# A change to a kernel

A Trainium2 kernel in Tile. Each change is traced through the code before it is run; then its result is given, and at the end why.

## The inputs

From the reference program:

~~~python
D_MODEL = 2048
BATCH = 1
SEQ = 256
DEPTH = 2
GRID_W = 64
MLA_HEADS = 8
Q_LORA = 512
KV_LORA = 512
QK_NOPE = 128
QK_ROPE = 64
V_HEAD = 128
ROPE_THETA = 10000.0
Q_BLOCK = 128
NA_HEADS = 8
NA_HEAD_DIM = 128
NA_KH = 8
NA_KW = 16
D_FF = 4 * D_MODEL
EPS = 1e-6
MLA_W = MLA_HEADS * V_HEAD
NA_W = NA_HEADS * NA_HEAD_DIM
IN_WIDTHS = (Q_LORA, KV_LORA, QK_ROPE, NA_W, NA_W, NA_W, D_MODEL, D_MODEL)
IN_SPLITS = tuple(int(v) for v in np.cumsum(IN_WIDTHS)[:-1])
IN_TOTAL = int(sum(IN_WIDTHS))
kernel_name = "hybrid_mla_natten_sqrelu_encoder"
_drawn_inputs = setup_inputs
def setup_inputs(seed: int = 0) -> dict:
    key = jax.random.key(seed)
    ks = jax.random.split(key, 16)
    f32 = jnp.float32
    def w(k, shape, fan_in):
        return jax.random.normal(k, shape, f32) * fan_in ** -0.5
    def gain(k, shape):
        return 1.0 + 0.01 * jax.random.normal(k, shape, f32)
    return {
        "x": jax.random.normal(ks[0], (BATCH, SEQ, D_MODEL), f32),
        "norm_mix": gain(ks[1], (DEPTH, D_MODEL)),
        "w_in": w(ks[2], (DEPTH, D_MODEL, IN_TOTAL), D_MODEL),
        "norm_qa": gain(ks[3], (DEPTH, Q_LORA)),
        "w_uq": w(ks[4], (DEPTH, Q_LORA, MLA_HEADS * (QK_NOPE + QK_ROPE)), Q_LORA),
        "norm_kva": gain(ks[5], (DEPTH, KV_LORA)),
        "w_ukv": w(ks[6], (DEPTH, KV_LORA, MLA_HEADS * (QK_NOPE + V_HEAD)), KV_LORA),
        "rpb": 0.02 * jax.random.normal(ks[7], (DEPTH, NA_HEADS, 2 * NA_KH - 1, 2 * NA_KW - 1), f32),
        "w_o_mla": w(ks[8], (DEPTH, MLA_W, D_MODEL), MLA_W),
        "w_o_na": w(ks[9], (DEPTH, NA_W, D_MODEL), NA_W),
        "w_out": w(ks[10], (DEPTH, D_MODEL, D_MODEL), D_MODEL),
        "norm_mlp": gain(ks[11], (DEPTH, D_MODEL)),
        "w_ff1": w(ks[12], (DEPTH, D_MODEL, D_FF), D_MODEL),
        "w_ff2": w(ks[13], (DEPTH, D_FF, D_MODEL), D_FF),
        "norm_final": gain(ks[14], (D_MODEL,)),
    }
def setup_inputs(seed=0):
    import zlib
    import numpy as np
    out = dict(_drawn_inputs(seed))
    spreads = {}
    factors = {'norm_mix': 8.0,
     'norm_qa': 8.0,
     'norm_kva': 8.0,
     'rpb': 8.0,
     'norm_mlp': 4.886,
     'norm_final': 5.589}
    for name, (base, spread) in spreads.items():
        noise = np.random.default_rng([zlib.crc32(name.encode()), seed]).standard_normal(out[name].shape)
        drawn = base * np.exp(spread * noise) if base else spread * noise
        out[name] = __import__('jax').numpy.asarray(drawn.astype(out[name].dtype))
    for name, factor in factors.items():
        out[name] = (out[name] * factor).astype(out[name].dtype)
    return out
~~~

## The kernel

This version passes the check below.

~~~python
from contextlib import ExitStack
import concourse.bass as bass
import concourse.tile as tile
from concourse import mybir
from concourse.masks import make_identity
from concourse._compat import with_exitstack
F32 = mybir.dt.float32
F32R = mybir.dt.float32r
AF = mybir.ActivationFunctionType
ALU = mybir.AluOpType
AX = mybir.AxisListType
P = 128
S = 256
D = 2048
DEPTH = 2
LORA = 512
HEADS = 8
NOPE, ROPE, VD = 128, 64, 128
GRID_W = 64
NA_KH, NA_KW = 8, 16
EPS = 1e-6
NEG = -1.0e30
RPB_W = 2 * NA_KW - 1
NC = D // P
C_Q, C_KV, C_KPE, C_QN, C_KN, C_VN, C_GA, C_GB = 0, 512, 1024, 1088, 2112, 3136, 4160, 6208
MLA_SCALE = float((NOPE + ROPE) ** -0.5)
NA_SCALE = float(128 ** -0.5)
G_MIX, G_MLP, G_QA, G_KVA, G_ALL = 0, 2 * NC, 4 * NC, 4 * NC + 8, 4 * NC + 16
NSLOT, SMALL, RBUFS, HBUFS = 52, 8, 3, 4
FIRST, SECOND = (3, 5), (2, 4, 6)
MIXED, MERGED = (1, 2, 3), (1, 2, 3)
ORDER = [0, 4, 1, 5, 2, 6, 3, 7]
SPACING, LAG1, LAG2 = 6, 13, 3
@with_exitstack
def trunk(ctx: ExitStack, tc: tile.TileContext, x, w_in, w_uq, w_ukv, rpb, w_o_mla, w_o_na,
          w_out, w_ff1, w_ff2, gains, gain_fin, cos, sin, turns, halves, mask, out):
    nc = tc.nc
    const = ctx.enter_context(tc.tile_pool(name="const", bufs=1))
    slots = ctx.enter_context(tc.tile_pool(name="slots", bufs=NSLOT))
    keep = ctx.enter_context(tc.tile_pool(name="keep", bufs=2))
    raws = ctx.enter_context(tc.tile_pool(name="raws", bufs=RBUFS))
    psum = ctx.enter_context(tc.tile_pool(name="psum", bufs=8, space=bass.MemoryType.PSUM))
    tmp = wpool = spool = None
    hbufs, smalls, strips = HBUFS, SMALL, False
    def bank():
        return psum.tile([P, 512], F32, tag="bank", name="bank", bufs=8)
    abank = bank
    def pair():
        return slots.tile([P, 512], F32R, tag="slot", name="pair")
    def wide():
        return slots.tile([P, 512], F32, tag="slot", name="wide")
    def small():
        return tmp.tile([P, S], F32, tag="small", name="small", bufs=smalls)
    keep.tile([P, 48], F32, name="phase", bufs=1)
    ident = const.tile([P, P], F32, name="ident")
    make_identity(nc, ident)
    ones = const.tile([P, P], F32, name="ones")
    nc.gpsimd.memset(ones, 1.0)
    mhalf = const.tile([P, 2], F32, name="mhalf")
    nc.gpsimd.memset(mhalf, -0.5)
    g_sb = const.tile([P, G_ALL], F32, name="g_sb")
    nc.scalar.dma_start(g_sb, gains)
    cos_sb = const.tile([P, S], F32, name="cos_sb")
    sin_sb = const.tile([P, S], F32, name="sin_sb")
    turn = const.tile([P, P], F32, name="turn")
    half = const.tile([P, 2], F32, name="half")
    mask_sb = const.tile([P, GRID_W], F32, name="mask_sb")
    def tables():
        for sb, src in ((mask_sb, mask), (cos_sb, cos), (sin_sb, sin), (turn, turns), (half, halves)):
            nc.sync.dma_start(sb, src)
    xt = [const.tile([P, D], F32, name=f"xt{t}") for t in range(2)]
    pending, queued, clock = [], [], [0, -100]
    def tick():
        clock[0] += 1
        for i, (ready, gen) in enumerate(pending):
            if ready <= clock[0]:
                advance(i)
                return
        if queued and clock[0] - clock[1] >= SPACING:
            clock[1] = clock[0]
            pending.append((clock[0], queued.pop(0)))
            advance(len(pending) - 1)
    def advance(i):
        gen = pending[i][1]
        lag = next(gen, None)
        if lag is None:
            pending.pop(i)
        else:
            pending[i] = (clock[0] + lag, gen)
    def drain():
        while pending or queued:
            if pending:
                clock[0] = max(clock[0], pending[0][0])
            tick()
    def start(gen, lag):
        pending.append((clock[0] + lag, gen))
    def have(acts, k):
        while acts[k] is None:
            advance(min(range(len(pending)), key=lambda i: pending[i][0]))
        return acts[k]
    def split(dst, src, scale=1.0):
        nc.scalar.activation(dst[:, :S], src, AF.Copy, scale=scale)
        if isinstance(scale, float) and scale == 1.0:
            nc.vector.tensor_tensor(dst[:, S:], src, dst[:, :S].bitcast(F32), op=ALU.subtract)
        else:
            nc.vector.scalar_tensor_tensor(dst[:, S:], src, scale, dst[:, :S].bitcast(F32),
                                           op0=ALU.mult, op1=ALU.subtract)
    def parts(src):
        hi, lo = (wpool.tile([P, 2048 if strips else 1024], F32R, tag=tag, name=tag,
                             bufs=3 if strips else hbufs)[:, :src.shape[-1]] for tag in ("hi", "lo"))
        nc.scalar.copy(hi, src)
        nc.vector.tensor_tensor(lo, src, hi.bitcast(F32), op=ALU.subtract)
        return hi, lo
    def weights(w, nk, c0, n, before=None):
        step = 2 if before else 4
        for k0 in range(0, nk, 2):
            if before:
                before(k0)
            if k0 % step == 0:
                raw = raws.tile([P, 2048], F32, tag="raw", name="raw", bufs=RBUFS)
                raw = raw[:, :step * n].rearrange("p (k n) -> p k n", n=n)
                nc.sync.dma_start(raw, w[k0 * P:(k0 + step) * P, c0:c0 + n].rearrange("(k p) n -> p k n", p=P))
                if strips:
                    his, los = (t.rearrange("p (k n) -> p k n", n=n) for t in parts(raw.rearrange("p k n -> p (k n)")))
            if strips:
                yield k0, his[:, k0 % 4:k0 % 4 + 2], los[:, k0 % 4:k0 % 4 + 2]
                continue
            hi = wpool.tile([P, 1024], F32R, tag="hi", name="hi", bufs=hbufs)
            lo = wpool.tile([P, 1024], F32R, tag="lo", name="lo", bufs=hbufs)
            hi, lo = (t[:, :2 * n].rearrange("p (k n) -> p k n", n=n) for t in (hi, lo))
            src = raw[:, k0 % step:k0 % step + 2]
            nc.scalar.copy(hi, src)
            nc.vector.tensor_tensor(lo, src, hi.bitcast(F32), op=ALU.subtract)
            yield k0, hi, lo
    def weights_twice(w, nk, c0, n):
        raw = raws.tile([P, 2048], F32, tag="raw", name="raw", bufs=RBUFS)
        raw = raw[:, :nk * n].rearrange("p (k n) -> p k n", n=n)
        nc.sync.dma_start(raw, w[:nk * P, c0:c0 + n].rearrange("(k p) n -> p k n", p=P))
        for k0 in range(0, nk, 8):
            hi = wpool.tile([P, 1024], F32R, tag="hi", name="hi", bufs=hbufs)
            lo = wpool.tile([P, 1024], F32R, tag="lo", name="lo", bufs=hbufs)
            hi, lo = (t.rearrange("p (k e n) -> p k e n", e=2, n=n) for t in (hi, lo))
            src = raw[:, k0:k0 + 8]
            for e in range(2):
                nc.scalar.copy(hi[:, :, e], src)
                nc.vector.tensor_tensor(lo[:, :, e], src, hi[:, :, e].bitcast(F32), op=ALU.subtract)
            hi, lo = (t.rearrange("p k e n -> p k (e n)") for t in (hi, lo))
            yield k0, hi, lo
    def mm_b(ps, wh, wl, a, first, last):
        nc.tensor.matmul(ps, wh, a, start=first, stop=False)
        nc.tensor.matmul(ps[:, :S], wl, a[:, :S], start=False, stop=last)
    def sides(a, t):
        if isinstance(a, list):
            return a[0][t], a[1][t]
        return a[:, t * P:(t + 1) * P], a[:, S + t * P:S + (t + 1) * P]
    def mm_a(ps, a, t, wh, wl, first, last):
        ah, al = sides(a, t)
        nc.tensor.matmul(ps, ah, wh, start=first, stop=False)
        nc.tensor.matmul(ps, ah, wl, start=False, stop=False)
        nc.tensor.matmul(ps, al, wh, start=False, stop=last)
    def group_a(ps, acts, k0, nk, wh, wl):
        for t in range(2):
            for k in range(2):
                for i, a in enumerate(sides(have(acts, k0 + k), t)):
                    nc.tensor.matmul(ps[t], a, wh[:, k], start=k0 + k + i == 0, stop=False)
            tick()
        for t in range(2):
            for k in range(2):
                nc.tensor.matmul(ps[t], sides(have(acts, k0 + k), t)[0], wl[:, k], start=False, stop=k0 + k == nk - 1)
        tick()
    def mm_3(ps, ah, al, bh, bl, first, last):
        nc.tensor.matmul(ps, ah, bh, start=first, stop=False)
        nc.tensor.matmul(ps, ah, bl, start=False, stop=False)
        nc.tensor.matmul(ps, al, bh, start=False, stop=last)
    def whole(ps):
        h = small()
        nc.scalar.copy(h, ps[:, S:])
        t = small()
        nc.vector.tensor_tensor(t, ps[:, :S], h, op=ALU.add)
        return t
    def gemm_a(w, c0, acts, evac):
        nk = len(acts)
        ps = [bank() for _ in range(2)]
        for k0, wh, wl in weights(w, nk, c0, 512):
            group_a(ps, acts, k0, nk, wh, wl)
        for t in range(2):
            evac(t, ps[t])
    def gemm_b(w, c0, acts, evac, before=None, ahead=None):
        nk = len(acts)
        ps = [bank() for _ in range(4)]
        for k0, wh, wl in weights(w, nk, c0, 512, before):
            for m in range(4):
                for k in range(2):
                    nc.tensor.matmul(ps[m], wh[:, k, m * P:(m + 1) * P], have(acts, k0 + k), start=k0 + k == 0, stop=False)
                tick()
            for m in range(4):
                for k in range(2):
                    nc.tensor.matmul(ps[m][:, :S], wl[:, k, m * P:(m + 1) * P], have(acts, k0 + k)[:, :S],
                                     start=False, stop=k0 + k == nk - 1)
        if ahead:
            ahead()
        for m in range(4):
            evac(m, ps[m])
    def rows_of(col):
        dg = [keep.tile([P, P], F32, tag="diag", name="diag", bufs=4) for _ in range(2)]
        for t in range(2):
            nc.vector.tensor_scalar_mul(dg[t], ident, col[:, t:t + 1])
        yield 8
        pb = abank()
        for t in range(2):
            nc.tensor.matmul(pb[:, t * P:(t + 1) * P], ones, dg[t], start=True, stop=True)
        row = keep.tile([P, S], F32, tag="rrow", name="rrow", bufs=4)
        nc.vector.tensor_copy(row, pb[:, :S])
        return row
    def root(v, width, name):
        nc.vector.tensor_scalar(v, v, 1.0 / width, EPS, op0=ALU.mult, op1=ALU.add)
        col = keep.tile([P, 2], F32, tag="rcol", name=name, bufs=6)
        nc.gpsimd.tensor_tensor(col, v, mhalf, op=ALU.pow)
        return col
    class Norm:
        def __init__(self, width):
            self.width, self.acc = width, None
        def add(self, t):
            if self.acc is None:
                self.acc = tmp.tile([P, S], F32, tag="acc", name="acc", bufs=2)
                nc.scalar.activation(self.acc, t, AF.Square)
                return
            sq = small()
            nc.scalar.activation(sq, t, AF.Square)
            nc.vector.tensor_tensor(self.acc, self.acc, sq, op=ALU.add)
        def scales(self):
            ps = abank()
            for t in range(2):
                nc.tensor.matmul(ps[:, 2 * t:2 * t + 2], self.acc[:, t * P:(t + 1) * P], ones[:, :2],
                                 start=True, stop=True)
            v = keep.tile([P, 2], F32, tag="var", name="var", bufs=2)
            nc.vector.tensor_copy(v, ps[:, 0:4:2])
            self.col = root(v, self.width, "col")
            self.row = yield from rows_of(self.col)
    class RowNorm:
        def __init__(self):
            self.sums = keep.tile([P, 2, 4], F32, tag="sums", name="sums", bufs=2)
        def add(self, t, c4):
            junk = keep.tile([P, 512], mybir.dt.bfloat16, tag="junk", name="junk", bufs=1)
            nc.scalar.activation(junk, xt[t][:, c4 * 512:(c4 + 1) * 512], AF.Square,
                                 accum_out=self.sums[:, t, c4:c4 + 1])
        def scale(self):
            v = keep.tile([P, 2], F32, tag="var", name="var", bufs=2)
            nc.vector.tensor_reduce(v, self.sums, axis=AX.X, op=ALU.add)
            self.col = root(v, D, "col")
        def scales(self):
            self.scale()
            self.half = keep.tile([P, 2], F32, tag="rcol", name="half", bufs=6)
            nc.vector.tensor_scalar_mul(self.half, self.col, 0.5)
            self.row = yield from rows_of(self.col)
    def sums_of(f):
        s = wide()
        a11, a21, a12, a22 = (f[:, i * P:(i + 1) * P] for i in range(4))
        s1, s2, s3, s4 = (s[:, i * P:(i + 1) * P] for i in range(4))
        nc.vector.tensor_tensor(s1, a21, a22, op=ALU.add)
        nc.vector.tensor_tensor(s2, s1, a11, op=ALU.subtract)
        nc.vector.tensor_tensor(s4, a12, s2, op=ALU.subtract)
        nc.vector.tensor_tensor(s3, a21, a11, op=ALU.subtract)
        return s
    def forms(blocks, pairs, sums):
        for j in pairs:
            s = sums_of(blocks[j])
            h, lw = pair(), pair()
            nc.scalar.copy(h, s)
            nc.vector.tensor_tensor(lw, s, h.bitcast(F32), op=ALU.subtract)
            sums[j] = h, lw
            yield 6
    def blocks(acts, sums, pairs):
        def get(j):
            a = [have(acts, 2 * j + i) for i in range(2)]
            hi, lo = ([x[:, o + t * P:o + (t + 1) * P] for x in a for t in range(2)] for o in (0, S))
            if j in pairs:
                for v, x in zip((hi, lo), have(sums, j)):
                    v += [x[:, i * P:(i + 1) * P] for i in range(4)]
            return hi, lo
        return get
    def turned_pair(src, c, dst, j, strassen, take):
        tp = abank()
        for i in range(2):
            for t in range(2):
                nc.tensor.transpose(tp[:, (2 * i + t) * P:(2 * i + t + 1) * P],
                                    src(t)[:, (2 * c + i) * P:(2 * c + i + 1) * P], ident)
        f = [wide()]
        take(f[0], tp)
        if strassen:
            f.append(sums_of(f[0]))
        hi, lo = [], []
        for src in f:
            h, lw = pair(), pair()
            nc.scalar.copy(h, src)
            nc.vector.tensor_tensor(lw, src, h.bitcast(F32), op=ALU.subtract)
            hi += [h[:, i * P:(i + 1) * P] for i in range(4)]
            lo += [lw[:, i * P:(i + 1) * P] for i in range(4)]
        dst[j] = hi, lo
        return
        yield
    def gemm_s(w, c0, get, order, pairs, evac):
        b, count, total = {}, {}, {i: 0 for i in range(1, 9)}
        for j in order:
            for i in (range(1, 8) if j in pairs else (2, 3, 4, 8)):
                total[i] += 3 if j in pairs else 6
        def mm(i, x, y):
            if i not in b:
                b[i], count[i] = bank(), 0
            count[i] += 1
            nc.tensor.matmul(b[i], x, y, start=count[i] == 1, stop=count[i] == total[i])
        def products(*todo):
            for n, (i, ah, al, wh, wl) in enumerate(todo):
                mm(i, ah, wh)
                mm(i, al, wh)
                if n % 2:
                    tick()
            for i, ah, al, wh, wl in todo:
                mm(i, ah, wl)
        def cut(src):
            out, step = [], 2048 if strips else 1024
            for c in range(0, src.shape[-1], step):
                hi, lo = parts(src[:, c:min(c + step, src.shape[-1])])
                out += [(hi[:, i:i + 512], lo[:, i:i + 512]) for i in range(0, hi.shape[-1], 512)]
            return out
        first = next(j for j in order if j in pairs)
        for j in order:
            raw = raws.tile([P, 2048], F32, tag="raw", name="raw", bufs=RBUFS)
            nc.sync.dma_start(raw.rearrange("p (k n) -> p k n", n=1024),
                              w[2 * j * P:(2 * j + 2) * P, c0:c0 + 1024].rearrange("(k p) n -> p k n", p=P))
            if j not in pairs:
                ws = cut(raw)
                ah, al = get(j)
                products(*((i, ah[2 * k + t], al[2 * k + t], *ws[2 * k + side])
                           for k in range(2) for i, t, side in ((2, 0, 1), (3, 0, 0), (4, 1, 1), (8, 1, 0))))
                continue
            if j == first:
                drain()
            if strips:
                whole_ts = spool.tile([P, 2048], F32, tag="sums", name="sums", bufs=1)
                ts = whole_ts[:, :1024], whole_ts[:, 1024:]
            else:
                ts = [tmp.tile([P, 1024], F32, tag="pp", name="sums", bufs=2) for _ in range(2)]
            t1, t3, t2, t4 = (s[:, i:i + 512] for s in ts for i in range(0, 1024, 512))
            nc.vector.tensor_tensor(ts[0].rearrange("p (a n) -> p a n", a=2),
                                    raw[:, :512].rearrange("p (a n) -> p a n", a=1).to_broadcast([P, 2, 512]),
                                    raw[:, 512:1536].rearrange("p (a n) -> p a n", a=2), op=ALU.subtract)
            nc.vector.tensor_tensor(t2, raw[:, 1024:1536], t1, op=ALU.subtract)
            nc.vector.tensor_tensor(t4, raw[:, 1536:], t2, op=ALU.subtract)
            w11, w22, w21 = cut(raw[:, 512:])
            w1, w3, w2, w4 = cut(whole_ts) if strips else cut(ts[0]) + cut(ts[1])
            (a11, _, a12, a22, s1, s2, s3, s4), (l11, _, l12, l22, r1, r2, r3, r4) = get(j)
            products((1, a11, l11, *w11), (2, a12, l12, *w21), (3, s4, r4, *w22), (5, s1, r1, *w1),
                     (7, s3, r3, *w3), (6, s2, r2, *w2), (4, a22, l22, *w4))
        r11, r22, r12, r21 = (wide() for _ in range(4))
        add = lambda o, a, c: nc.vector.tensor_tensor(o, a, c, op=ALU.add)
        nc.scalar.copy(r11, b[1])
        add(r22, r11, b[6])
        add(r12, r22, b[5])
        add(r21, r22, b[7])
        add(r22, r21, b[5])
        add(r12, r12, b[3])
        add(r11, r11, b[2])
        add(r22, r22, b[8])
        add(r21, r21, b[4])
        evac({(0, 1): r11, (0, 0): r12, (1, 1): r21, (1, 0): r22})
    def turned(src, c4, dst, scale, sums, pairs):
        for c in range(0, 4, 2):
            tp = abank()
            for i in range(2):
                for t in range(2):
                    nc.tensor.transpose(tp[:, (2 * i + t) * P:(2 * i + t + 1) * P],
                                        src(t)[:, (c + i) * P:(c + i + 1) * P], ident)
            j = 2 * c4 + c // 2
            if j in pairs:
                f = wide()
                for i in range(2):
                    nc.scalar.activation(f[:, i * S:(i + 1) * S], tp[:, i * S:(i + 1) * S], AF.Copy,
                                         scale=scale(2 * j + i))
            for i in range(2):
                a = pair()
                if j in pairs:
                    split(a, f[:, i * S:(i + 1) * S])
                else:
                    split(a, tp[:, i * S:(i + 1) * S], scale(2 * j + i))
                dst[2 * j + i] = a
            if j in pairs:
                sums[j] = f
            yield 1
    def turned_x(c4, dst, g0, sums):
        return turned(lambda t: xt[t][:, c4 * 512:(c4 + 1) * 512], c4, dst,
                      lambda c: g_sb[:, g0 + c:g0 + c + 1], sums, MIXED)
    def normed(norm, src, g):
        a = pair()
        split(a, src, g_sb[:, g:g + 1])
        norm.add(src)
        return a
    def rope(t, put):
        pr = abank()[:, :S]
        nc.tensor.matmul(pr, turn, t, start=True, stop=True)
        u = small()
        nc.vector.tensor_tensor(u, pr, sin_sb, op=ALU.mult)
        nc.vector.tensor_tensor(t, t, cos_sb, op=ALU.mult)
        nc.vector.tensor_tensor(t, t, u, op=ALU.add)
        put(t)
        return
        yield
    def softmax_pv(s, scale, vt, j, put):
        nmx = tmp.tile([P, 2], F32, tag="nmx", name="nmx", bufs=4)
        nc.vector.tensor_reduce(nmx, s, axis=AX.X, op=ALU.max, negate=True)
        if scale != 1.0:
            nms = tmp.tile([P, 2], F32, tag="nmx", name="nms", bufs=4)
            nc.vector.tensor_scalar_mul(nms, nmx, scale)
            nmx = nms
        p = tmp.tile([P, 2, S], F32, tag="sp", name="p", bufs=3)
        sm = tmp.tile([P, 2], F32, tag="sm", name="sm", bufs=4)
        for b in range(2):
            nc.scalar.activation(p[:, b], s[:, b], AF.Exp, bias=nmx[:, b:b + 1], scale=scale,
                                 accum_out=sm[:, b:b + 1])
        inv = tmp.tile([P, 2], F32, tag="inv", name="inv", bufs=4)
        nc.vector.reciprocal(inv, sm)
        for b in range(2):
            nc.vector.tensor_scalar_mul(p[:, b], p[:, b], inv[:, b:b + 1])
        yield LAG1
        pt = abank().rearrange("p (k q) -> p k q", k=2)
        for k in range(2):
            for b in range(2):
                nc.tensor.transpose(pt[:, k, b * P:(b + 1) * P], p[:, b, k * P:(k + 1) * P], ident)
        pp = tmp.tile([P, 2, 512], F32R, tag="pp", name="pp", bufs=2)
        nc.scalar.copy(pp[:, :, :S], pt)
        nc.vector.tensor_tensor(pp[:, :, S:], pt, pp[:, :, :S].bitcast(F32), op=ALU.subtract)
        yield LAG2
        po = abank()[:, :S]
        js = slice(j * P, (j + 1) * P)
        for k in range(2):
            mm_3(po, vt[k][0][:, js], vt[k][1][:, js], pp[:, k, :S], pp[:, k, S:], k == 0, k == 1)
        o = pair()
        split(o, po)
        put(o)
    def values(ps, col, t):
        vh = slots.tile([P, 512], F32R, tag="slot", name="vh")
        vl = slots.tile([P, 512], F32R, tag="slot", name="vl")
        nc.scalar.activation(vh, ps, AF.Copy, scale=col[:, t:t + 1])
        nc.vector.scalar_tensor_tensor(vl, ps, col[:, t:t + 1], vh.bitcast(F32),
                                       op0=ALU.mult, op1=ALU.subtract)
        return vh, vl
    def to_pair(norm, dst):
        def evac(m, ps):
            t = whole(ps)
            nc.vector.tensor_tensor(t, t, norm.row, op=ALU.mult)
            dst[m] = pair()
            split(dst[m], t)
        return evac
    def na_head(l, h, q, k, vt, put):
        mb = tmp.tile([P, 6, GRID_W], F32, tag="mb", name="mb", bufs=2)
        for e in range(2):
            src = rpb[l, h, 5 - e]
            nc.gpsimd.dma_start(
                mb[e * 64:(e + 1) * 64],
                bass.AP(tensor=src.tensor, offset=src.offset + 15,
                        ap=[[RPB_W - 1, GRID_W], [GRID_W * RPB_W, 6], [1, GRID_W]]))
        nc.gpsimd.tensor_tensor(mb, mb, mask_sb.rearrange("p (o k) -> p o k", o=1).to_broadcast(
            [P, 6, GRID_W]), op=ALU.add)
        ps_s = abank().rearrange("p (b k) -> p b k", b=2)
        for b in range(2):
            mm_3(ps_s[:, b], q[:, b * P:(b + 1) * P], q[:, S + b * P:S + (b + 1) * P],
                 k[:, :S], k[:, S:], True, True)
        s = tmp.tile([P, 2, S], F32, tag="sp", name="s", bufs=3)
        for b in range(2):
            nc.vector.scalar_tensor_tensor(
                s[:, b], ps_s[:, b], NA_SCALE, mb[:, 2 - 2 * b:6 - 2 * b].rearrange("p i k -> p (i k)"),
                op0=ALU.mult, op1=ALU.add)
        yield from softmax_pv(s, 1.0, vt, h % 4, put)
    def mla_head(h, qn, qr, kn, ke, vt, put):
        ps_s = abank().rearrange("p (b k) -> p b k", b=2)
        for b in range(2):
            bs, ls = slice(b * P, (b + 1) * P), slice(S + b * P, S + (b + 1) * P)
            mm_3(ps_s[:, b], qn[:, bs], qn[:, ls], kn[:, :S], kn[:, S:], True, False)
            mm_3(ps_s[:, b], qr[0][:, bs], qr[0][:, ls], ke[:, :S], ke[:, S:], False, True)
        yield from softmax_pv(ps_s, MLA_SCALE, vt, h % 2, put)
    def key_pe(ke):
        def put(t):
            for e in range(2):
                ke[e] = pair()
                split(ke[e], t, half[:, e:e + 1])
        return put
    def query_pe(qr):
        def put(t):
            qr[0] = pair()
            split(qr[0], t)
        return put
    def setter(dst, h):
        def put(o):
            dst[h] = o
        return put
    norm = RowNorm()
    xg, xf4 = [None] * NC, [None] * (NC // 2)
    def load(c4):
        for t in range(2):
            nc.sync.dma_start(xt[t][:, c4 * 512:(c4 + 1) * 512], x[t * P:(t + 1) * P, c4 * 512:(c4 + 1) * 512])
    def enter(k0):
        if k0 == 0:
            load(0)
        if 2 <= k0 <= 6:
            load(k0 // 2)
        if k0 % 4 == 0:
            enter.gen = turned_x(k0 // 4, xg, G_MIX, xf4)
        next(enter.gen)
        if k0 % 4:
            for t in range(2):
                norm.add(t, k0 // 4)
        if k0 == 8:
            tables()
    for l in range(DEPTH):
        half_a = ExitStack()
        hbufs, smalls, strips = HBUFS, SMALL, False
        wpool = half_a.enter_context(tc.tile_pool(name="wpool", bufs=4, reuse_waits="tile"))
        tmp = half_a.enter_context(tc.tile_pool(name="tmp", bufs=2, reuse_waits="tile"))
        wi = w_in[l]
        mix = norm
        def scaled(mix=mix, first=l == 0):
            if first:
                start(mix.scales(), 0)
            if not hasattr(mix, "row"):
                drain()
        att_na, ke = [None] * HEADS, [None] * 2
        for g in range(2):
            qn, kn = [None] * 4, [None] * 4
            gemm_b(wi, C_QN + g * 512, xg, to_pair(mix, qn), enter if l == g == 0 else None,
                   scaled if g == 0 else None)
            gemm_b(wi, C_KN + g * 512, xg, to_pair(mix, kn))
            ps = [bank() for _ in range(2)]
            for k0, wh, wl in weights(wi, NC, C_VN + g * 512, 512):
                group_a(ps, xg, k0, NC, wh, wl)
                tick()
            vt = [values(ps[t], mix.col, t) for t in range(2)]
            for j in range(4):
                h = g * 4 + j
                queued.append(na_head(l, h, qn[j], kn[j], vt, setter(att_na, h)))
        nq, nkv = Norm(LORA), Norm(LORA)
        cq, ckv = [None] * 4, [None] * 4
        def latent(dst, n, g0):
            def evac(m, ps):
                t = whole(ps)
                nc.vector.tensor_tensor(t, t, mix.row, op=ALU.mult)
                dst[m] = normed(n, t, g0 + m)
            return evac
        gemm_b(wi, C_Q, xg, latent(cq, nq, G_QA + 4 * l))
        start(nq.scales(), 10)
        xs4 = [None] * (NC // 2)
        start(forms(xf4, MIXED, xs4), 10)
        gemm_b(wi, C_KV, xg, latent(ckv, nkv, G_KVA + 4 * l))
        start(nkv.scales(), 10)
        ps = bank()
        for k0, wh, wl in weights_twice(wi, NC, C_KPE, ROPE):
            for k in range(8):
                mm_b(ps, wh[:, k], wl[:, k], xg[k0 + k], k0 + k == 0, k0 + k == NC - 1)
        t = whole(ps)
        nc.vector.tensor_tensor(t, t, mix.row, op=ALU.mult)
        start(rope(t, key_pe(ke)), 8)
        part, other = {}, {}
        def gate(th, g):
            def evac(r):
                for i in range(2):
                    for t in range(2):
                        nc.scalar.activation(r[t, i], r[t, i], AF.Tanh, scale=mix.half[:, t:t + 1])
                        th[t, 2 * g + i] = r[t, i]
            return evac
        def local(c4):
            def merge(t, ps):
                m = part[t, c4]
                nc.vector.scalar_tensor_tensor(m, m, 1.0, ps, op0=ALU.add, op1=ALU.mult)
            gemm_a(w_o_na[l], c4 * 512, att_na, merge)
        mixed = blocks(xg, xs4, MIXED)
        gemm_s(wi, C_GB, mixed, ORDER, MIXED, gate(part, 0))
        local(0)
        local(1)
        gemm_s(wi, C_GB + 1024, mixed, ORDER, MIXED, gate(part, 1))
        for g in range(2):
            gemm_s(wi, C_GA + g * 1024, mixed, ORDER, MIXED, gate(other, g))
        att = [None] * HEADS
        for g in range(4):
            qn, kn, qr = [None] * 2, [None] * 2, [None]
            wk = [(wh[:, k], wl[:, k]) for _, wh, wl in weights(w_uq[l], 4, g * 384, 384) for k in range(2)]
            ps = bank()
            for k in range(4):
                mm_b(ps, wk[k][0][:, 2 * NOPE:], wk[k][1][:, 2 * NOPE:], cq[k], k == 0, k == 3)
            tick()
            t = whole(ps)
            nc.vector.tensor_tensor(t, t, nq.row, op=ALU.mult)
            start(rope(t, query_pe(qr)), 7)
            for m in range(2):
                ps = bank()
                ms = slice(m * NOPE, (m + 1) * NOPE)
                for k in range(4):
                    mm_b(ps, wk[k][0][:, ms], wk[k][1][:, ms], cq[k], k == 0, k == 3)
                    if k % 2:
                        tick()
                to_pair(nq, qn)(m, ps)
            wk = [(wh[:, k], wl[:, k]) for _, wh, wl in weights(w_ukv[l], 4, g * 512, 512) for k in range(2)]
            for m in range(2):
                ps = bank()
                ms = slice(m * 256, m * 256 + NOPE)
                for k in range(4):
                    mm_b(ps, wk[k][0][:, ms], wk[k][1][:, ms], ckv[k], k == 0, k == 3)
                    if k % 2:
                        tick()
                to_pair(nkv, kn)(m, ps)
            vv = lambda w: w.rearrange("p (h x) -> p h x", x=NOPE + VD)[:, :, NOPE:]
            vt = []
            for t in range(2):
                ps = bank()[:, :2 * VD]
                for k in range(4):
                    mm_a(ps, ckv[k], t, vv(wk[k][0]), vv(wk[k][1]), k == 0, k == 3)
                    if k % 2:
                        tick()
                v = pair()
                split(v, ps, nkv.col[:, t:t + 1])
                vt.append((v[:, :S], v[:, S:]))
            for j in range(2):
                h = g * 2 + j
                queued.append(mla_head(h, qn[j], qr, kn[j], ke[j], vt, setter(att, h)))
        local(2)
        local(3)
        mg, ms4, mf4 = [None] * NC, [None] * (NC // 2), [None] * (NC // 2)
        for c4 in range(4):
            def merge(t, ps):
                m, h = part[t, c4], other[t, c4]
                nc.vector.scalar_tensor_tensor(h, h, 1.0, ps, op0=ALU.add, op1=ALU.mult)
                nc.vector.tensor_tensor(m, m, h, op=ALU.add)
                if t == 1:
                    start(turned(lambda t, c4=c4: part[t, c4], c4, mg, lambda c: 0.5, mf4, MERGED), 4)
            gemm_a(w_o_mla[l], c4 * 512, att, merge)
            if c4 == 2:
                start(forms(mf4, MERGED, ms4), 4)
        half_a.close()
        last = l == DEPTH - 1
        half_b = ExitStack()
        strips = True
        spool = half_b.enter_context(tc.tile_pool(name="spool", bufs=1, reuse_waits="tile"))
        wpool = half_b.enter_context(tc.tile_pool(name="wpool2", bufs=4, reuse_waits="tile"))
        tmp = half_b.enter_context(tc.tile_pool(name="tmp2", bufs=2, reuse_waits="tile"))
        mlp = RowNorm()
        xg = [None] * (NC // 2)
        def gained(j):
            def take(f, tp):
                for i in range(2):
                    c = G_MLP + l * NC + 2 * j + i
                    nc.scalar.activation(f[:, i * S:(i + 1) * S], tp[:, i * S:(i + 1) * S], AF.Copy,
                                         scale=g_sb[:, c:c + 1])
            return take
        for g in range(2):
            def residual(r):
                for i in range(2):
                    c4 = 2 * g + i
                    for t in range(2):
                        xs = xt[t][:, c4 * 512:(c4 + 1) * 512]
                        nc.vector.tensor_tensor(xs, xs, r[t, i], op=ALU.add)
                        mlp.add(t, c4)
                    for c in range(2):
                        start(turned_pair(lambda t, c4=c4: xt[t][:, c4 * 512:(c4 + 1) * 512], c, xg, 2 * c4 + c,
                                          2 * c4 + c in FIRST, gained(2 * c4 + c)), 4)
            gemm_s(w_out[l], g * 1024, blocks(mg, ms4, MERGED), ORDER, MERGED, residual)
        mlp.scale()
        norm = RowNorm()
        nxt, nxt4 = [None] * NC, [None] * (NC // 2)
        def counted(c4):
            for t in range(2):
                norm.add(t, c4)
            if not last:
                start(turned_x(c4, nxt, G_MIX + (l + 1) * NC, nxt4), 4)
        NB = 4
        for b in range(NB):
            hid = [None] * (NC // 2)
            for g in range(2):
                def relu2(r):
                    for i in range(2):
                        for t in range(2):
                            nc.scalar.activation(r[t, i], r[t, i], AF.Relu, scale=mlp.col[:, t:t + 1])
                    for i in range(2):
                        for c in range(2):
                            j = 4 * g + 2 * i + c
                            start(turned_pair(lambda t, i=i: r[t, i], c, hid, j, j in SECOND,
                                              lambda f, tp: nc.scalar.activation(f, tp, AF.Square)), 2)
                gemm_s(w_ff1[l], b * D + g * 1024, lambda j: have(xg, j), range(8), FIRST, relu2)
            if last and b == NB - 1:
                gfin = [wide() for _ in range(4)]
                for c4 in range(4):
                    nc.gpsimd.dma_start(gfin[c4], gain_fin[:, c4 * 512:(c4 + 1) * 512].to_broadcast([P, 512]))
            w2 = w_ff2[l][b * D:(b + 1) * D, :]
            for g in range(1 if b == NB - 1 else 2):
                def residual2(r):
                    for i in range(2):
                        for t in range(2):
                            xs = xt[t][:, g * 1024 + i * 512:g * 1024 + (i + 1) * 512]
                            if b < NB - 1:
                                nc.gpsimd.dma_start(xs, r[t, i], accum_op=ALU.add)
                            else:
                                nc.vector.tensor_tensor(xs, xs, r[t, i], op=ALU.add)
                        if b == NB - 1:
                            counted(2 * g + i)
                gemm_s(w2, g * 1024, lambda j: have(hid, j), range(8), SECOND, residual2)
            if b == NB - 1:
                rows = [[v[2 * k:2 * k + 2] for v in h] for h in hid for k in range(2)]
                for c4 in range(2, 4):
                    def residual3(t, ps):
                        xs = xt[t][:, c4 * 512:(c4 + 1) * 512]
                        nc.vector.tensor_tensor(xs, ps, xs, op=ALU.add)
                        if t:
                            counted(c4)
                    gemm_a(w2, c4 * 512, rows, residual3)
        xg, xf4 = nxt, nxt4
        if not last:
            start(norm.scales(), 10)
        half_b.close()
    drain()
    norm.scale()
    for c4 in range(4):
        for t in range(2):
            cs = slice(c4 * 512, (c4 + 1) * 512)
            o = wide()
            nc.vector.scalar_tensor_tensor(o, xt[t][:, cs], norm.col[:, t:t + 1], gfin[c4],
                                           op0=ALU.mult, op1=ALU.mult)
            nc.sync.dma_start(out[t * P:(t + 1) * P, cs], o)
def _constants():
    import numpy as np
    inv = np.float32(1.0) / np.power(10000.0, np.arange(0, ROPE, 2) / ROPE).astype(np.float32)
    ang = (np.arange(S, dtype=np.float32)[:, None] * inv[None, :]).astype(np.float64)
    cos, sin = np.cos(ang).T, np.sin(ang).T
    cos = np.tile(cos, (4, 1)).astype(np.float32)
    sin = np.tile(np.concatenate([-sin, sin]), (2, 1)).astype(np.float32)
    p = np.arange(P)
    turns = (p[:, None] == (p ^ 32)[None, :]).astype(np.float32)
    halves = np.stack([p < 64, p >= 64], axis=1).astype(np.float32)
    c = np.arange(GRID_W)
    start = np.clip(c - NA_KW // 2, 0, GRID_W - NA_KW)[:, None]
    ok = (c[None, :] >= start) & (c[None, :] < start + NA_KW)
    mask = np.where(ok, 0.0, NEG).astype(np.float32)
    return {"cos": cos, "sin": sin, "turns": turns, "halves": halves, "mask": np.concatenate([mask, mask])}
def kernel(x, norm_mix, w_in, norm_qa, w_uq, norm_kva, w_ukv, rpb, w_o_mla, w_o_na, w_out,
           norm_mlp, w_ff1, w_ff2, norm_final):
    import numpy as np
    import concourse.bacc as bacc
    from concourse.bass_utils import run_bass_kernel_spmd
    cols = lambda a: np.asarray(a).reshape(-1, P).T
    gains = np.ascontiguousarray(np.concatenate(
        [cols(a) for a in (norm_mix, norm_mlp, norm_qa, norm_kva)], axis=1))
    rpb = np.asarray(rpb)
    rpb = np.broadcast_to(rpb[:, :, :, None, :], rpb.shape[:3] + (GRID_W, RPB_W))
    ins = {
        "x": np.ascontiguousarray(np.asarray(x).reshape(S, D)), "w_in": w_in, "w_uq": w_uq,
        "w_ukv": w_ukv, "rpb": rpb, "w_o_mla": w_o_mla, "w_o_na": w_o_na, "w_out": w_out,
        "w_ff1": w_ff1, "w_ff2": w_ff2, "gains": gains,
        "gain_fin": np.asarray(norm_final).reshape(1, D), **_constants(),
    }
    w_uq = np.asarray(w_uq).reshape(DEPTH, LORA, HEADS // 2, 2, NOPE + ROPE)
    ins["w_uq"] = np.concatenate([w_uq[..., :NOPE].reshape(DEPTH, LORA, HEADS // 2, 2 * NOPE),
                                  w_uq[..., NOPE:].reshape(DEPTH, LORA, HEADS // 2, 2 * ROPE)],
                                 axis=-1).reshape(DEPTH, LORA, HEADS * (NOPE + ROPE))
    nc = bacc.Bacc("TRN2", target_bir_lowering=False, num_devices=1, dynamic_dma_scratch_size=8192)
    arrays, args = {}, []
    for name, a in ins.items():
        a = np.ascontiguousarray(a)
        arrays[f"in_{name}"] = a
        args.append(nc.dram_tensor(f"in_{name}", a.shape, mybir.dt.from_np(a.dtype), kind="ExternalInput").ap())
    args.append(nc.dram_tensor("out_0", (S, D), F32, kind="ExternalOutput").ap())
    with tile.TileContext(nc, schedule_with_timeline_sim=True) as tc:
        trunk(tc, *args)
    r = run_bass_kernel_spmd(nc, [arrays], core_ids=[0])
    return np.asarray(r.results[0]["out_0"]).reshape(1, S, D)
~~~

## The check

Each version is built for the chip and then run in the instruction-level simulator with its race detector on. The run must end, and the outputs must be finite and agree with the reference within bounds. A version can fail by a data race, a semaphore race, a deadlock, NaN or inf, wrong values, a read of memory that it has not written, or a refusal by the build. The simulator fills memory that was never written with NaN and refuses most reads of bytes that still belong to an earlier tile. Tile gives a tile its slot at its first write; tiles of one tag take their slots in the order in which the code first writes them, while other ready work may be reordered; a deadlock over slots is found when the kernel is built.

## Change 1, to the kernel above

~~~diff
--- before.py
+++ after.py
@@ -28,8 +28,8 @@
 G_MIX, G_MLP, G_QA, G_KVA, G_ALL = 0, 2 * NC, 4 * NC, 4 * NC + 8, 4 * NC + 16
 NSLOT, SMALL, RBUFS, HBUFS = 52, 8, 3, 4
 FIRST, SECOND = (3, 5), (2, 4, 6)
-MIXED, MERGED = (1, 2, 3), (1, 2, 3)
-ORDER = [0, 4, 1, 5, 2, 6, 3, 7]
+MIXED, MERGED = (0, 1, 2, 3), (0, 1, 2, 3)
+ORDER = [4, 5, 0, 1, 6, 2, 3, 7]
 SPACING, LAG1, LAG2 = 6, 13, 3
 @with_exitstack
 def trunk(ctx: ExitStack, tc: tile.TileContext, x, w_in, w_uq, w_ukv, rpb, w_o_mla, w_o_na,
~~~

### Trace

1. Hunk, line one: `MIXED, MERGED` gain pair index 0. This reaches `turned` (one more `f = wide()`), `forms` (one more `s`, `h`, `lw`), `blocks`, and the totals in `gemm_s`. The pool involved is tag "slot", `NSLOT` = 52. Line two: `ORDER` becomes `[4, 5, 0, 1, 6, 2, 3, 7]`. This changes the order of weight loads, of the banks' first writes, and the position of the `drain()` at `first`.

2. Do the start and stop counts still close? Pairs are 0,1,2,3, plain blocks are 4,5,6,7. Each pair gives 3 matmuls to banks 1 to 7, so 12. Each plain block gives 6 to banks 2, 3, 4, 8, so 24. Totals: banks 1, 5, 6, 7 get 12; 2, 3, 4 get 36; 8 gets 24. `products` issues exactly `ah·wh`, `al·wh`, `ah·wl` per tuple, and a plain block has two tuples per bank. `count[i] == total[i]` is reached once per bank, on its last matmul. Each of the eight accumulators has its own bank, so one start flag cannot clear another group's bits. Closed.

3. Are pair 0's operands present? `turned` for c4 = 0, c = 0 gives j = 0, now in `pairs`, so `f` is written and `sums[0] = f`. In layer 0, `enter` runs this in the first `gemm_b`, well before `start(forms(xf4, MIXED, xs4), 10)`. For the merged side, `forms(mf4, ...)` starts after c4 = 2, when c4 = 0 has had two `gemm_a` passes of 12 ticks each. `blocks` returns 8 entries for j = 0, matching the eight-way unpacking. The algebra of the pair branch holds for any j. Closed.

4. Does the new order find its blocks? First trip j = 4 needs `acts[8]` and `acts[9]`, and `have` advances pending generators until they exist. The first pair is j = 0, the third trip, where `drain()` runs. Python order holds.

5. Does tag "slot" still fit? Each `pair()` and `wide()` takes one slot. Take the evacuation of the first GA call, `gemm_s(wi, C_GA + 0, ..., gate(other, 0))`. Tiles that still have later readers:
   - `xg`: 16, read again by the GA call for g = 1.
   - `xs4`: two per pair, now 4 pairs, so 8, also read by that call.
   - `cq` 4 and `ckv` 4, read by the MLA loop.
   - `ke`: 2, read by `mla_head`.
   - `att_na`: 8, read by `local(2)` and `local(3)` after the MLA loop.
   - `part`: 8, from the two GB calls.

   That is 50. The `xf4` tiles and the temporary `s` of `forms` are dead by then.

6. That evacuation does `r11, r22, r12, r21 = (wide() for _ in range(4))`, all kept in `other`. The need is 54 against 52. With the former three pairs the same sum is 16+6+4+4+2+8+8+4 = 52, exactly `NSLOT`, so the constant was sized to this point.

7. Does the shortage resolve itself? First writes run `r11` (from b[1]), `r22` (from b[6]), then `r12`. The two free slots go to `r11` and `r22`; `r12` has none. A slot can come free only from the listed tiles. The `xg` and `xs4` tiles wait for the second GA call; `cq`, `ckv`, `ke` and `att_na` wait for code still later.

8. Could the second GA call advance enough to free `xg[8]`? Its first block j = 4 opens banks 2, 3, 4, 8, so it needs four PSUM tiles. `bufs=8` and the first GA call holds all eight. Only b[1] and b[6] have been fully read; b[5] waits for `add(r12, r22, b[5])`, and b[7], b[3], b[2], b[8], b[4] come later. Two of the four banks open; block 4's products to banks 4 and 8 cannot start, so its `xg` tiles keep readers.

9. Could `local(2)` be pulled ahead to release `att_na`? Its `bank()` tiles follow the second GA call's in tag "bank", and first writes within a tag go in code order. No. The cycle is: `r12` waits for a slot, the slot for GA g = 1 matmuls, those for banks, the banks for `r12`.

10. Other places: the `w_out` call has its 16 `mg` plus 8 `ms4`, with the attention tiles dead, so there is room. No dtype, shape or new operand changes, and the per-partition space of the pools is unchanged.

11. Weighing: counts, values and availability hold; the slot demand exceeds the pool by two in layer 0, on any schedule that keeps tag order. The forecast is a deadlock over slots, found at build.

Verdict before the run: it deadlocks (chance of passing: 4 in 100).

### Result

The version deadlocked.

~~~text
DeadlockException: Deadlock detected!
Tile wide_3397 (needed by I-3401, InstTensorTensor from kernel.py::356) is waiting for a slot of tag 'slot' of pool 'slots' (bufs=52); all of that tag's slots are held by pair_1052, pair_110, pair_1108, pair_113, pair_1188, pair_148, pair_151, pair_1708, pair_1774, pair_1830, pair_1860, pair_1870, pair_1881, pair_1892, pair_190, pair_1921, pair_193, pair_1983, pair_1984, pair_2030, pair_2031, pair_2068, pair_2069, pair_2115, pair_2116, pair_2138, pair_2148, pair_2159, pair_2170, pair_228, pair_2298, pair_2301, pair_231, pair_265, pair_268, pair_303, pair_306, pair_340, pair_343, pair_373, pair [cut]
Tile bank_3431 (needed by I-3432, InstMatmult from kernel.py::311) is waiting for a slot of tag 'bank' (without tag= or offset=, a tile's tag is its name) of pool 'psum' (bufs=8); all of that tag's slots are held by bank_3088, bank_3091, bank_3094, bank_3177, bank_3180, bank_3422, bank_3425, bank_3428.
Tile hi_3491 (needed by I-3493, InstTensorCopy from kernel.py::111) is waiting for a slot of tag 'hi' (without tag= or offset=, a tile's tag is its name) of pool 'wpool' (bufs=4); all of that tag's slots are held by hi_3414, hi_3418, hi_3452, hi_3456.
Tile raw_3610 (needed by I-3611, InstDMACopy from kernel.py::329) is waiting for a slot of tag 'raw' (without tag= or offset=, a tile's tag is its name) of pool 'raws' (bufs=3); all of that tag's slots are held by raw_3484, raw_3532, raw_3576.
Tile sums_3534 (needed by I-3536, InstTensorTensor from kernel.py::345) is waiting for a slot of tag 'pp' of pool 'tmp' (bufs=2); all of that tag's slots are held by sums_3486, sums_3487.
If the tiles on a line above must be live at the same time, raise bufs= for their tag or give some of them another tag.
  line 767, in kernel: with tile.TileContext(nc, schedule_with_timeline_sim=True) as tc:
~~~

## Trying a fix

Step 6 of the trace names this fault: `wide_3397` is `r12` of the first GA call, whose copies bring 54 live tiles against `bufs=52`. Two slots cost 4096 bytes per partition; `SMALL` at 5 and `rrow` at 3 return exactly that during the first half, where space is tightest.

~~~diff
--- before.py
+++ after.py
@@ -27,5 +27,5 @@
 NA_SCALE = float(128 ** -0.5)
 G_MIX, G_MLP, G_QA, G_KVA, G_ALL = 0, 2 * NC, 4 * NC, 4 * NC + 8, 4 * NC + 16
-NSLOT, SMALL, RBUFS, HBUFS = 52, 8, 3, 4
+NSLOT, SMALL, RBUFS, HBUFS = 54, 5, 3, 4
 FIRST, SECOND = (3, 5), (2, 4, 6)
 MIXED, MERGED = (0, 1, 2, 3), (0, 1, 2, 3)
@@ -210,5 +210,5 @@
         for t in range(2):
             nc.tensor.matmul(pb[:, t * P:(t + 1) * P], ones, dg[t], start=True, stop=True)
-        row = keep.tile([P, S], F32, tag="rrow", name="rrow", bufs=4)
+        row = keep.tile([P, S], F32, tag="rrow", name="rrow", bufs=3)
         nc.vector.tensor_copy(row, pb[:, :S])
         return row
~~~

The evacuation now gets its 54 slots exactly. The pools of the first half still total 220160 bytes, and those of the second rise from 216704 to 219776, so both fit. Three `rrow` tiles cover `mix`, `nq` and `nkv`; five `small` tiles cover an evacuation and waiting `rope` inputs. The risks are another peak of slots, a stall over the fewer `small` tiles, and the rounding of one more Strassen pair per product. They weigh less than the closed count. Chance of passing: 84 in 100.

The patched version passed the check.

The run confirms that 54 slots break the cycle and that the five `small` and three `rrow` tiles suffice; it was not run on a chip. The patch cures the fault and keeps all four pairs in both tuples, giving up room for overlap in those two tags. "whose copies bring 54 live tiles" is loose on one point: of the four results a copy writes `r11` alone; `add` writes the others.

## Why change 1 failed

The trace has the right cause. Tile gives a slot at the first write and takes it back after the last reader, and within a tag first writes keep code order. So four results kept in `other` need room beside every tile that later code still reads. The old three pairs left exactly that room and no more. The rule comes from the code's live tiles and the message.

On a chip. The build stops while the instructions are being ordered, so no program exists and nothing reaches a chip.

The trace in hindsight. Steps 5 to 7 decided it, and the recount agrees.

Step 8 is false in "Only b[1] and b[6] have been fully read" and "Two of the four banks open". The message shows three newer banks held, `bank_3422`, `bank_3425` and `bank_3428`, and the fourth, `bank_3431`, waiting. The third freed bank is likely b[2]: `add(r11, r11, b[2])` needs only `r11` and that bank, and may run while `r12` waits. For the same reason its "products to banks 4 and 8 cannot start" holds only for bank 8. The cycle stands.

Step 1 is false in part, without effect on the forecast. Its two lines together change the order of the weight loads, but not "the banks' first writes" or "the position of the `drain()`". Before and after, two plain blocks come first and open banks 2, 3, 4, 8, and the first pair, with its `drain()`, is the third trip.

The results confirm the cross-wait between slots and banks. The patched version keeps four `MERGED` pairs and passes, which bears out step 10's room at `w_out` with 54 slots; with 52 it was not reached.

To carry over. When a change adds a kept form per block, add up every live tile of the shared tag at the tightest evacuation, with the results still to be written, and compare it with `bufs`. Then check whether the work that would free a slot waits for anything that the evacuation still holds, such as its banks here.
